# A change to a kernel

A Trainium2 kernel in Tile. Each change is traced through the code before it is run; then its result is given, and at the end why.

## The inputs

From the reference program:

~~~python
D_MODEL = 1024
BATCH = 1
SEQ = 512
DEPTH = 2
GRID_W = 64
CTX_LEN = 256
CONV_DIM = 512
CONV_K = 31
ML_HEADS = 4
ML_HEAD_DIM = 128
ML_DIM = ML_HEADS * ML_HEAD_DIM
ML_CHUNK = 128
MLA_HEADS = 8
QK_NOPE = 64
QK_ROPE = 32
V_HEAD = 64
Q_LORA = 768
KV_LORA = 256
ROPE_THETA = 10000.0
ROPE_FREQ = QK_ROPE // 4
MLA_SCALE = (QK_NOPE + QK_ROPE) ** -0.5
Q_BLOCK = 128
D_FF = 4 * D_MODEL
N_BRANCH = 3
LN_EPS = 1e-5
COLS = (2 * CONV_DIM, 3 * ML_DIM, ML_DIM, 4 * ML_HEADS, Q_LORA, KV_LORA, QK_ROPE, N_BRANCH * D_MODEL)
IN_SPLITS = tuple(int(s) for s in np.cumsum(COLS)[:-1])
N_IN = int(sum(COLS))
OFF_GIF = COLS[0] + COLS[1] + COLS[2]
kernel_name = 'hybrid_conv_mlstm_mla_block'
~~~

The reference program's inputs, by name, type and shape:

~~~text
x: float32 [1, 512, 1024]
c: float32 [1, 1024]
ctx: float32 [1, 256, 1024]
c_ctx: float32 [1024]
w_mod: float32 [2, 1024, 6144]
b_mod: float32 [2, 6144]
w_in: float32 [2, 1024, 7216]
b_in: float32 [2, 7216]
w_dw: float32 [2, 31, 512]
b_dw: float32 [2, 512]
conv_norm_g: float32 [2, 512]
conv_norm_b: float32 [2, 512]
w_conv_out: float32 [2, 512, 1024]
mlstm_norm_g: float32 [2, 512]
w_mlstm_out: float32 [2, 512, 1024]
q_norm_g: float32 [2, 768]
w_uq: float32 [2, 768, 768]
kv_norm_g: float32 [2, 256]
w_ukv: float32 [2, 256, 1024]
w_mla_out: float32 [2, 512, 1024]
w_out: float32 [2, 1024, 1024]
b_out: float32 [2, 1024]
ln1_g: float32 [2, 1024]
ln1_b: float32 [2, 1024]
w1: float32 [2, 1024, 4096]
b1: float32 [2, 4096]
w2: float32 [2, 4096, 1024]
b2: float32 [2, 1024]
ln2_g: float32 [2, 1024]
ln2_b: float32 [2, 1024]
~~~

## The kernel

This version passes the check below. Parts that the changes do not touch are left out, as marked.

~~~python
import math
import numpy as np
import concourse.bass as bass
import concourse.tile as tile
from concourse import mybir
F32 = mybir.dt.float32
F32R = mybir.dt.float32r
AF = mybir.ActivationFunctionType
OP = mybir.AluOpType
AX = mybir.AxisListType
L, D, S, SC = 2, 1024, 512, 256
T = S + SC
NT = T // 128
CD, CK, FF = 512, 31, 4096
MH = 4
AH, NOPE, ROPE, QK = 8, 64, 32, 96
QL, KVL = 768, 256
GRID_W, THETA = 64, 10000.0
EPS = 1e-5
ALPHA = (2 * L) ** 0.25
KSCALE = 128.0 ** -0.5
ASCALE = QK ** -0.5
BIG = 1e30
MT_VAL, MT_GATE, MT_K, MT_Q, MT_O, MT_CQ, MT_CKV, MT_G = 0, 4, 8, 12, 16, 20, 26, 28
N_MT = 52
VG0, VG1 = 272, 288
COLS = [("b_in", N_MT), ("b_mod", 48), ("w_dw", 4 * CK), ("b_dw", 4), ("cn_g", 4), ("cn_b", 4), ("ml_g", 4),
        ("qn_g", 6), ("kvn_g", 2), ("b_out", 8), ("ln1_g", 8), ("ln1_b", 8), ("b1", 32), ("b2", 8),
        ("ln2_g", 8), ("ln2_b", 8)]
OFF, _o = {}, 0
for _n, _w in COLS:
    OFF[_n] = _o
    _o += _w
N_COLS = _o
def build(tc, I, out, dbg=None):
    nc = tc.nc
    V, A, G, PE = nc.vector, nc.scalar, nc.gpsimd, nc.tensor
    from contextlib import ExitStack
    ctx = ExitStack()
    cp = ctx.enter_context(tc.tile_pool(name="const", bufs=1))
    wp = ctx.enter_context(tc.tile_pool(name="w", bufs=3))
    gp = ctx.enter_context(tc.tile_pool(name="gen", bufs=35))
    vp = ctx.enter_context(tc.tile_pool(name="v", bufs=12))
    mp = ctx.enter_context(tc.tile_pool(name="mw", bufs=8))
    sp = ctx.enter_context(tc.tile_pool(name="small", bufs=6))
    pp = ctx.enter_context(tc.tile_pool(name="psum", bufs=1, space=bass.MemoryType.PSUM))
    dp = ctx.enter_context(tc.tile_pool(name="dram", bufs=1, space=bass.MemoryType.DRAM))
    def slot(name, dt=F32):
        return gp.tile([128, T], dt, name=name, tag="s")
    def vtile(name):
        return vp.tile([128, 4, 129], F32, name=name, tag="v")
    def wtile(name):
        return mp.tile([128, 512], F32, name=name, tag="m")
    def pg():
        return pp.tile([128, T], F32, name="pg", tag="g", bufs=2)
    def pt():
        return pp.tile([128, 512], F32, name="pt", tag="t", bufs=4)
    def load(src, n):
        t = wp.tile([128, 1152], F32, name="wr", tag="wr")
        nc.sync.dma_start(t[:, :n], src)
        return t[:, :n]
    def mload(src):
        n = src.shape[1]
        t = mp.tile([128, 512], F32, name="ml", tag="m")
        nc.sync.dma_start(t[:, :n], src)
        return t[:, :n]
    def small(n, name, bufs=6):
        return sp.tile([128, n], F32, name=name, bufs=bufs)
    cst = cp.tile([128, 640], F32, name="cst")
    ident, mask_f, mask_b = cst[:, 0:128], cst[:, 128:256], cst[:, 256:384]
    sel_f, sel_b = cst[:, 384:512], cst[:, 512:640]
    cc = cp.tile([128, 8, 2], F32, name="cc")
    nc.sync.dma_start(cc, I["cvec"])
    rope_t = cp.tile([128, 4, 2, ROPE], F32, name="rope_t")
    cols = [cp.tile([128, N_COLS], F32, name=f"cols{l}") for l in range(L)]
    ones = cp.tile([128, 1], F32, name="ones")
    G.memset(ones, 1.0)
    mhalf = cp.tile([128, 4], F32, name="mhalf")
    G.memset(mhalf, -0.5)
    def col(l, name, i):
        o = OFF[name] + i
        return cols[l][:, o:o + 1]
    def colv(l, name, n):
        return cols[l][:, OFF[name]:OFF[name] + n]
    def late_loads():
        nc.sync.dma_start(cols[1], I["cols"][1])
        nc.sync.dma_start(rope_t, I["rope"])
    sil = cp.tile([128, 8, 32], F32, name="sil")
    G.memset(sil, 0.0)
    ct = small(16, "ct", 1)
    A.activation(ct, cc.rearrange("p a b -> p (a b)"), AF.Tanh, scale=0.5)
    ch = small(16, "ch", 1)
    V.tensor_scalar(ch, cc.rearrange("p a b -> p (a b)"), 0.5, None, op0=OP.mult)
    V.scalar_tensor_tensor(sil[:, :, 0:2], ct.rearrange("p (a b) -> p a b", b=2), 1.0,
                           ch.rearrange("p (a b) -> p a b", b=2), op0=OP.add, op1=OP.mult)
    MC = [cp.tile([128, 48, 2], F32, name=f"mod{l}") for l in range(L)]
    def mod_pieces(l, r, order=((0, 1, 2, 3),)):
        for gs in order:
            ps = pt()
            for k in range(8):
                for i, g in enumerate(gs):
                    w = wtile("wm")
                    c0 = r * 2048 + g * 512
                    nc.sync.dma_start(w, I["w_mod"][l, k * 128:(k + 1) * 128, c0:c0 + 512])
                    PE.matmul(ps[32 * i:32 * i + 32, :], sil[:, k, :], w, start=(k == 0), stop=(k == 7),
                              tile_position=(0, 32 * i))
                    if i % 2:
                        yield
            ng = len(gs)
            rows = wtile("modrows")
            A.copy(rows[:32 * ng], ps[:32 * ng])
            p2 = pt()
            for t in range(4):
                PE.transpose(p2[:, t * 32 * ng:(t + 1) * 32 * ng], rows[:32 * ng, t * 128:(t + 1) * 128],
                             ident[:32 * ng, :32 * ng])
            o = OFF["b_mod"] + r * 16
            st = gs[1] - gs[0]
            gsl = slice(gs[0], gs[-1] + 1, st)
            V.tensor_tensor(MC[l][:, r * 16:(r + 1) * 16, :].rearrange("p (g t) v -> p g t v", g=4)[:, gsl],
                            p2[:, :128 * ng].rearrange("p (t g j) -> p g t j", t=4, g=ng)[:, :, :, 0:2],
                            cols[l][:, o:o + 16].rearrange("p (g t o) -> p g t o", g=4, o=1)[:, gsl]
                            .to_broadcast([128, ng, 4, 2]), op=OP.add)
    def bc2(ap):
        n = ap.shape[1]
        return ap.rearrange("p (n o) -> p n o", o=1).to_broadcast([128, n, 2])
    def pcol(name):
        return cp.tile([128, 8, 2], F32, name=name)
    def affine(l, name, g, b, sc, sh):
        p, q = pcol(name + "p"), pcol(name + "q")
        V.scalar_tensor_tensor(p, sc, 1.0, bc2(g), op0=OP.add, op1=OP.mult)
        V.scalar_tensor_tensor(q, sc, 1.0, bc2(b), op0=OP.add, op1=OP.mult)
        V.tensor_tensor(q, q, sh, op=OP.add)
        return p, q
    def plan():
        for l in range(L):
            ng = 3 if l < L - 1 else 2
            fm = lambda i, e=V: (("fm", l, i), I["w_in_fm"][l, i], 1024, e)
            k4 = lambda nm, i: ((nm, l, i), I[nm][l, i], 1024, V)
            for j in range(4):
                yield fm(MT_VAL + j)
                yield fm(MT_GATE + j)
            for i, m in enumerate((VG0, VG0, VG1, VG1)):
                yield ("w_vg", l, i), I["w_vg"][l, i, :, :4 * m], 4 * m, V
            for i in range(MT_K, MT_K + 8):
                yield fm(i)
            for i in range(MT_G, MT_G + 24):
                yield fm(i, G)
            for i in range(MT_O, MT_O + 4):
                yield fm(i, G)
            for nm in ("w_co", "w_mo"):
                for i in range(4):
                    yield k4(nm, i)
            for i in (MT_CKV, MT_CKV + 1, *range(MT_CQ, MT_CQ + 6)):
                yield fm(i)
            for i in range(2):
                yield k4("w_ukv", i)
            for i in range(4):
                yield ("w_uq", l, i), I["w_uq"][l, i], 1152, V
            for i in range(4):
                yield k4("w_ao", i)
            for _ in range(ng):
                for i in range(8):
                    yield k4("w_out", i)
            for f in range(8):
                for j in range(4):
                    yield k4("w1", 4 * f + j)
                for _ in range(ng if f == 7 else 1):
                    for i in range(4):
                        yield ("w2", l, f, i), I["w2"][l, f, i], 1024, V
    LOOK = 2
    todo, staged = plan(), []
    def ahead(k):
        while len(staged) < k:
            p = next(todo, None)
            if p is None:
                return
            staged.append((p[0], wload(*p[1:])))
    def wget(*key):
        ahead(1)
        k, w = staged.pop(0)
        assert k == key, (k, key)
        ahead(LOOK)
        return w
    def wload(src, n, eng):
        r = wp.tile([128, 1152], F32, name="wr", tag="wr")
        nc.sync.dma_start(r[:, :n], src)
        h = wp.tile([128, 1152], F32R, name="wh", tag="wh")
        lo = wp.tile([128, 1152], F32R, name="wl", tag="wl")
        A.copy(h[:, :n], r[:, :n])
        eng.tensor_sub(lo[:, :n], r[:, :n], h[:, :n])
        return h, lo
    def mm3(ps, hs, ls, xh, xl, first, last):
        PE.matmul(ps, hs, xh, start=first, stop=False)
        PE.matmul(ps, hs, xl, start=False, stop=False)
        PE.matmul(ps, ls, xh, start=False, stop=last)
    def split(name, src, n):
        h, lo = slot(name + "h", F32R), slot(name + "l", F32R)
        A.copy(h[:, :n], src)
        V.tensor_sub(lo[:, :n], src, h[:, :n])
        return h, lo
    def gemm(w, koff, nk, act, spec):
        ps = pg()
        if isinstance(spec, int):
            spec = [(0, 512, 0), (512, spec, 512)][:1 + (spec > 512)]
        for c0, c1, o in spec:
            for k in range(nk):
                a, b = (koff + k) * 128, (koff + k + 1) * 128
                mm3(ps[:, o:o + c1 - c0], w[0][:, a:b], w[1][:, a:b], act[k][0][:, c0:c1], act[k][1][:, c0:c1],
                    k == 0, k == nk - 1)
        return ps
    def ln_groups(src, nk, groups, emit, base=0):
        for tts in groups:
            ns = []
            for tt in tts:
                c0 = tt * 128 - base
                pss, st = [], small(12, "st")
                for hf in range(nk // 4):
                    ps = pt()
                    for i in range(4):
                        PE.transpose(ps[:, i * 128:(i + 1) * 128], src[hf * 4 + i][:, c0:c0 + 128], ident)
                    V.bn_stats(st[:, hf * 6:(hf + 1) * 6], ps)
                    pss.append(ps)
                mv = small(2, "mv")
                V.bn_aggr(mv, st[:, :6 * (nk // 4)])
                rs = small(2, "rs")
                V.tensor_scalar(rs[:, 0:1], mv[:, 1:2], EPS, None, op0=OP.add)
                G.tensor_tensor(rs[:, 0:1], rs[:, 0:1], mhalf[:, 0:1], op=OP.pow)
                V.scalar_tensor_tensor(rs[:, 1:2], mv[:, 0:1], -1.0, rs[:, 0:1], op0=OP.mult, op1=OP.mult)
                row = []
                for ps in pss:
                    n = wtile("ln")
                    A.activation(n, ps, AF.Identity, bias=rs[:, 1:2], scale=rs[:, 0:1])
                    row.append(n)
                ns.append(row)
            if emit is None:
                yield tts, ns
                continue
            c0, c1 = tts[0] * 128, tts[-1] * 128 + 128
            for k in range(nk):
                ps = pt()
                for i, tt in enumerate(tts):
                    PE.transpose(ps[:, i * 128:(i + 1) * 128],
                                 ns[i][k // 4][:, (k % 4) * 128:(k % 4 + 1) * 128], ident)
                emit(k, c0, c1, ps[:, :c1 - c0])
        return
    def ln_fm(src, nk, groups, emit, base=0):
        for _ in ln_groups(src, nk, groups, emit, base):
            pass
    mods = iter(())
    def pull(k):
        for _ in range(k):
            next(mods, None)
    xs_dram = dp.tile([8, 128, T], F32, name="xs_dram")
    z_dram = dp.tile([3, 8, 128, T], F32, name="z_dram")
    from itertools import chain
    GX, GC = [0, 1, 2, 3], [4, 5]
    one_sc = pcol("one_sc")
    u = []
    xin = []
    for hf in range(2):
        pieces = mod_pieces(0, 0, ((hf, 2 + hf),))
        for _ in range(8):
            next(pieces)
        if not hf:
            nc.sync.dma_start(cst, I["consts"])
            nc.sync.dma_start(cols[0], I["cols"][0])
        next(pieces, None)
        for k in range(4 * hf, 4 * hf + 4):
            t = slot("x0")
            nc.sync.dma_start(t, I["xc"][k])
            xin.append(t)
            if k < 2:
                ahead(k + 1)
        k4 = slice(4 * hf, 4 * hf + 4)
        V.tensor_scalar(one_sc[:, k4], MC[0][:, 8 + 4 * hf:12 + 4 * hf, :], 1.0, None, op0=OP.add)
        for k in range(4 * hf, 4 * hf + 4):
            x0 = xin[k]
            uf = slot("uf")
            for v, (c0, c1) in enumerate(((0, S), (S, T))):
                A.activation(uf[:, c0:c1], x0[:, c0:c1], AF.Identity, bias=MC[0][:, k, v:v + 1],
                             scale=one_sc[:, k, v:v + 1])
            u.append(split("u", uf, T))
    late_loads()
    hbin = []
    for l in range(L):
        t = cp.tile([128, N_MT], F32, name=f"hbin{l}")
        V.tensor_scalar(t, colv(l, "b_in", N_MT), 0.5, None, op0=OP.mult)
        hbin.append(t)
    kb, bg = [], []
    for l in range(L):
        t = cp.tile([128, 4], F32, name=f"kb{l}")
        V.tensor_scalar(t, colv(l, "b_in", N_MT)[:, MT_K:MT_K + 4], KSCALE, None, op0=OP.mult)
        kb.append(t)
        t = cp.tile([128, 8], F32, name=f"bg{l}")
        V.tensor_tensor(t, colv(l, "b_in", N_MT)[:, MT_CQ:MT_CQ + 8], colv(l, "qn_g", 8), op=OP.mult)
        bg.append(t)
    hcn = []
    for l in range(L):
        t = cp.tile([128, 8], F32, name=f"hcn{l}")
        V.tensor_scalar(t, colv(l, "cn_g", 8), 0.5, None, op0=OP.mult)
        hcn.append(t)
    for l in range(L):
        full = l < L - 1
        n = T if full else S
        groups = [GX, GC] if full else [GX]
        qts = sum(groups, [])
        segs = [(0, S), (S, T)] if full else [(0, S)]
        tg_ = [([0, 1], 0, 0, 256), ([2, 3], 0, 256, 512)] + ([(GC, 1, S, T)] if full else [])
        split_spec = [(a, b, a) for _, _, a, b in tg_]
        if l == 0:
            mods = chain(mod_pieces(0, 1), mod_pieces(0, 2))
        B = lambda i: col(l, "b_in", i)
        HB = lambda i: hbin[l][:, i:i + 1]
        resid = I["xc"] if l == 0 else xs_dram
        def win(i, cols_n):
            return gemm(wget("fm", l, i), 0, 8, u, cols_n)
        bvg = cp.tile([128, VG0 + VG1], F32, name=f"bvg{l}", tag="bvg")
        nc.sync.dma_start(bvg, I["b_vg"][l:l + 1, :].to_broadcast([128, VG0 + VG1]))
        hc, ca = [], []
        for j in range(4):
            ps = win(MT_VAL + j, n)
            val = slot("val")
            A.activation(val[:, :n], ps[:, :n], AF.Identity, bias=HB(MT_VAL + j), scale=0.5)
            ps = win(MT_GATE + j, n)
            tg = slot("tg")
            A.activation(tg[:, :n], ps[:, :n], AF.Tanh, bias=HB(MT_GATE + j), scale=0.5)
            h = slot("hc")
            V.scalar_tensor_tensor(h[:, :n], tg[:, :n], 1.0, val[:, :n], op0=OP.add, op1=OP.mult)
            hc.append(h)
            pull(4)
        def conv_taps():
            for j in range(4):
                acc = slot("ca")
                ca.append(acc)
                wd = lambda t: col(l, "w_dw", j * CK + t)
                h = hc[j]
                V.tensor_scalar(acc[:, :n], h[:, :n], wd(15), col(l, "b_dw", j), op0=OP.mult, op1=OP.add)
                for d in [x for i in range(1, 16) for x in (-i, i)]:
                    for s0, s1 in ((0, S), (S, n)):
                        if s1 <= s0:
                            continue
                        a, b = max(s0, s0 - d), min(s1, s1 - d)
                        V.scalar_tensor_tensor(acc[:, a:b], h[:, a + d:b + d], wd(15 + d), acc[:, a:b],
                                               op0=OP.mult, op1=OP.add)
                    yield
        taps = conv_taps()
        def some_taps(k):
            for _ in range(k):
                next(taps, None)
        vt = []
        for tt in range(NT):
            t = vtile("vt")
            G.memset(t[:, :, 128:129], 1.0)
            vt.append(t)
        gt = slot("gt").rearrange("p (t j) -> p t j", t=NT)
        G.memset(gt, 0.0)
        kr = cp.tile([128, NT, ROPE], F32, name=f"kr{l}", tag="kr")
        for hf, w_n in ((0, VG0), (1, VG1)):
            ws = [wget("w_vg", l, hf * 2 + q) for q in range(2)]
            for tt in range(NT):
                ps = pg()
                t0 = tt * 128
                for k in range(8):
                    wh, wl = ws[k // 4]
                    a, b = (k % 4) * w_n, (k % 4 + 1) * w_n
                    uh, ul = u[k]
                    o = ps[:, :w_n]
                    PE.matmul(o, uh[:, t0:t0 + 128], wh[:, a:b], start=(k == 0), stop=False)
                    PE.matmul(o, uh[:, t0:t0 + 128], wl[:, a:b], start=False, stop=False)
                    PE.matmul(o, ul[:, t0:t0 + 128], wh[:, a:b], start=False, stop=(k == 7))
                bo = hf * VG0
                V.tensor_tensor(vt[tt][:, 2 * hf:2 * hf + 2, 0:128], ps[:, 0:256].rearrange("p (h d) -> p h d", h=2),
                                bvg[:, bo:bo + 256].rearrange("p (h d) -> p h d", h=2), op=OP.add)
                if hf == 0:
                    V.tensor_tensor(gt[:, tt, :].rearrange("p (g j) -> p g j", g=4)[:, :, 0:4],
                                    ps[:, 256:272].rearrange("p (g j) -> p g j", g=4),
                                    bvg[:, 256:272].rearrange("p (g j) -> p g j", g=4), op=OP.add)
                else:
                    V.tensor_tensor(kr[:, tt, :], ps[:, 256:288], bvg[:, VG0 + 256:VG0 + 288], op=OP.add)
        R = slot("rows")
        for tts in ([0, 1, 2, 3], [4, 5]):
            ps = pt()
            for i, tt in enumerate(tts):
                PE.transpose(ps[:, i * 128:(i + 1) * 128], gt[:, tt, :], ident)
            c0, c1 = tts[0] * 128, tts[-1] * 128 + 128
            A.copy(R[:, c0:c1], ps[:, :c1 - c0])
        r36 = slice(0, 36)
        li, fr = R[r36], R[64:100]
        lf = slot("lf")[r36]
        ab = slot("ab")[r36]
        A.activation(ab, fr, AF.Abs)
        A.activation(ab, ab, AF.Exp, scale=-1.0)
        ln = slot("lnr")[r36]
        A.activation(ln, ab, AF.Ln, bias=1.0)
        nd = slot("ndr")[r36]
        V.tensor_scalar(nd, ab, 1.0, None, op0=OP.add)
        V.scalar_tensor_tensor(nd, nd, 1.0, ab, op0=OP.subtract, op1=OP.subtract)
        V.tensor_scalar(lf, fr, 0.0, None, op0=OP.min)
        V.tensor_sub(lf, lf, ln)
        V.tensor_tensor(lf, lf, nd, op=OP.add)
        bc = ab
        zero = nd
        V.memset(zero, 0.0)
        for tt in range(NT):
            a, b = tt * 128, tt * 128 + 128
            V.tensor_tensor_scan(bc[0:4, a:b], lf[0:4, a:b], zero[0:4, a:b], 0.0, op0=OP.add, op1=OP.add)
            rv = slice(b - 1, a - 1 if a else None, -1)
            V.tensor_tensor_scan(bc[32:36, rv], lf[32:36, rv], zero[32:36, rv], 0.0, op0=OP.add, op1=OP.add)
        m = ln
        V.memset(m, 0.0)
        V.tensor_tensor_scan(m[0:4, S:T], lf[0:4, S:T], li[0:4, S:T], 0.0, op0=OP.add, op1=OP.max)
        V.tensor_tensor_scan(m[0:4, 0:S], lf[0:4, 0:S], li[0:4, 0:S], m[0:4, T - 1:T], op0=OP.add, op1=OP.max)
        V.tensor_tensor_scan(m[32:36, ::-1], lf[32:36, ::-1], li[32:36, ::-1], 0.0, op0=OP.add, op1=OP.max)
        mprev = small(NT, "mprev", 1)[r36]
        V.memset(mprev, 0.0)
        V.tensor_copy(mprev[0:4, 5:6], m[0:4, 639:640])
        V.tensor_copy(mprev[0:4, 0:1], m[0:4, 767:768])
        V.tensor_copy(mprev[0:4, 1:4], m[0:4, 127:511:128])
        V.tensor_copy(mprev[32:36, 0:5], m[32:36, 128:768:128])
        g_ = li
        V.tensor_sub(g_, li, bc)
        M_ = bc
        V.tensor_sub(M_, m, bc)
        mlast = small(NT, "mlast", 1)[r36]
        V.memset(mlast, 0.0)
        V.tensor_copy(mlast[0:4, :], M_[0:4, 127:768:128])
        V.tensor_copy(mlast[32:36, :], M_[32:36, 0:768:128])
        def chunks(ap):
            return ap.rearrange("p (t j) -> p t j", t=NT)
        def cbc(ap):
            return ap.rearrange("p (t o) -> p t o", o=1).to_broadcast([36, NT, 128])
        A_ = lf
        V.tensor_tensor(chunks(A_), cbc(mprev), chunks(M_), op=OP.subtract)
        A.activation(A_, A_, AF.Exp)
        W_ = zero
        V.tensor_tensor(chunks(W_), chunks(g_), cbc(mlast), op=OP.subtract)
        A.activation(W_, W_, AF.Exp)
        E_ = m
        A.activation(E_, m, AF.Exp, scale=-1.0)
        kinds = {}
        for name, src in (("g", g_), ("M", M_), ("A", A_), ("W", W_), ("E", E_)):
            ps = pt()
            for tt in range(NT):
                PE.transpose(ps[:, tt * 36:(tt + 1) * 36], src[:, tt * 128:(tt + 1) * 128], ident[r36, r36])
            c = cp.tile([128, NT, 2, 4], F32, name=f"col{name}{l}", tag=f"col{name}")
            pv = ps[:, :NT * 36].rearrange("p (t j) -> p t j", t=NT)
            for d in range(2):
                A.copy(c[:, :, d, :], pv[:, :, 32 * d:32 * d + 4])
            kinds[name] = c
        ast = cp.tile([128, 2, NT, 4], F32, name=f"ast{l}", tag="ast")
# ... lines 451 to 468 left out
        cst_ = [cp.tile([128, 4, 129], F32, name=f"cs{l}{d}", tag=f"cs{d}") for d in range(2)]
        order = ([4, 5, 0, 1, 2, 3], [5, 4, 3, 2, 1, 0])
        hacc = {}
        ht = [None] * 4
        def mstep(j, d):
            tt = order[d][j]
            c0, c1 = tt * 128, tt * 128 + 128
            if tt in qts:
                ps = pt()
                for h in range(MH):
                    PE.transpose(ps[:, h * 128:(h + 1) * 128],
                                 kinds["M"][:, tt, d, h:h + 1].to_broadcast([128, 128]), ident)
                dm = wtile("dm")
                msk = (mask_f, mask_b)[d]
                V.tensor_tensor(dm.rearrange("p (h s) -> p h s", h=4), ps.rearrange("p (h s) -> p h s", h=4),
                                msk[:, None, :].to_broadcast([128, 4, 128]), op=OP.add)
                for h in range(MH):
                    A.activation(dm[:, h * 128:(h + 1) * 128], dm[:, h * 128:(h + 1) * 128], AF.Exp,
# ... lines 487 to 490 left out
                P = wtile("P")
                V.tensor_tensor(P, dm, ps, op=OP.mult)
                ndt = mp.tile([128, 4, 129], F32, name="ndt", tag="m")
# ... lines 494 to 502 left out
                for hp in range(2):
# ... lines 504 to 511 left out
                    else:
                        V.tensor_copy(o, pv)
                rd = small(4, "rd")
                V.scalar_tensor_tensor(rd, ndt[:, :, 128], -1.0, ndt[:, :, 128], op0=OP.mult, op1=OP.max)
                V.tensor_tensor(rd, rd, kinds["E"][:, tt, d, :], op=OP.max)
                V.reciprocal(rd, rd)
                rb = rd.rearrange("p (h o) -> p h o", o=1).to_broadcast([128, 4, 128])
                if tt not in hacc:
                    hacc[tt] = vtile("hacc")
                    V.tensor_tensor(hacc[tt][:, :, 0:128], ndt[:, :, 0:128], rb, op=OP.mult)
# ... lines 522 to 525 left out
            if j < NT - 1:
                ps = pt()
                for h in range(MH):
                    PE.transpose(ps[:, h * 128:(h + 1) * 128], kT[h][:, c0:c1], ident)
                kw = wtile("kw")
                V.tensor_tensor(kw.rearrange("p (h d) -> p h d", h=4), ps.rearrange("p (h d) -> p h d", h=4),
                                kinds["W"][:, tt, d, :].rearrange("p (h o) -> p h o", o=1)
                                .to_broadcast([128, 4, 128]), op=OP.mult)
                for hp in range(2):
                    ps = pt()
# ... lines 536 to 546 left out
        def mnorm(tt):
            hv = hacc[tt]
            st = small(24, "mst", 3)
            mv = small(8, "mmv", 3)
            for h in range(MH):
                V.bn_stats(st[:, h * 6:(h + 1) * 6], hv[:, h, 0:128])
                V.bn_aggr(mv[:, 2 * h:2 * h + 2], st[:, h * 6:(h + 1) * 6])
            rs = small(4, "mrs", 3)
            V.tensor_scalar(rs, mv.rearrange("p (h s) -> p h s", s=2)[:, :, 1], EPS, None, op0=OP.add)
            G.tensor_tensor(rs, rs, mhalf, op=OP.pow)
# ... lines 557 to 563 left out
        def gate(b, mt):
            ps = win(MT_G + b * 8 + mt, n)
            t = slot("gt_")
            A.activation(t[:, :n], ps[:, :n], AF.Tanh, bias=HB(MT_G + b * 8 + mt), scale=0.5)
            return t
        sa = []
        def conv_emit(k, c0, c1, ps):
            w_ = c1 - c0
            if c0 == 0:
                sa.append((slot("sah", F32R), slot("sal", F32R)))
            th, y = wtile("th"), wtile("y")
            A.activation(th[:, :w_], ps, AF.Tanh, bias=hcn[l][:, 4 + k:5 + k], scale=hcn[l][:, k:k + 1])
            V.tensor_scalar(y[:, :w_], ps, hcn[l][:, k:k + 1], hcn[l][:, 4 + k:5 + k], op0=OP.mult, op1=OP.add)
            V.scalar_tensor_tensor(y[:, :w_], th[:, :w_], 1.0, y[:, :w_], op0=OP.add, op1=OP.mult)
            A.copy(sa[k][0][:, c0:c1], y[:, :w_])
            V.tensor_sub(sa[k][1][:, c0:c1], y[:, :w_], sa[k][0][:, c0:c1])
        for b in range(3):
            for mt in range(8):
                g = gate(b, mt)
                nc.sync.dma_start(z_dram[b, mt, :, :n], g[:, :n])
                some_taps(6)
                if b * 8 + mt == 20:
# ... lines 586 to 593 left out
        def merge(b, wname, act):
            for mp2 in range(4):
                w = wget(wname, l, mp2)
                for i in range(2):
                    mt = 2 * mp2 + i
                    ps = gemm(w, 4 * i, 4, act, n)
                    for c0, c1 in segs:
                        g = mload(z_dram[b, mt, :, c0:c1])
                        V.scalar_tensor_tensor(g, g, 1.0, ps[:, c0:c1], op0=OP.add, op1=OP.mult)
                        if b:
                            z0 = mload(z_dram[b - 1, mt, :, c0:c1])
                            G.tensor_tensor(g, g, z0, op=OP.add)
                        nc.sync.dma_start(z_dram[b, mt, :, c0:c1], g)
        for h in range(MH):
            t = slot("ht")
            for tts in groups:
                ps = pt()
                for i, tt in enumerate(tts):
                    PE.transpose(ps[:, i * 128:(i + 1) * 128], hnorm[tt][:, h, 0:128], ident)
                c0, c1 = tts[0] * 128, tts[-1] * 128 + 128
                V.scalar_tensor_tensor(t[:, c0:c1], ot[h][:, c0:c1], 1.0, ps[:, :c1 - c0], op0=OP.add, op1=OP.mult)
# ... lines 615 to 618 left out
        def latent(mt0, nt, gname, nn, scale):
# ... lines 620 to 633 left out
            r = cp.tile([128, NT], F32, name=f"r{gname}{l}", tag=f"r{gname}")
# ... lines 635 to 638 left out
            V.tensor_scalar(r[:, :ntt], ps[:, :ntt], scale ** -2 / (128 * nt), EPS * scale ** -2, op0=OP.mult, op1=OP.add)
            G.tensor_tensor(r[:, :ntt], r[:, :ntt], mhalf[:, 0:1].to_broadcast([128, ntt]), op=OP.pow)
            return act, r
        ckv, rkv = latent(MT_CKV, 2, "kvn_g", T, 1.0)
        cq, rq = latent(MT_CQ, 6, "qn_g", n, ASCALE)
        def rope(x, tt, nh):
            y = sp.tile([128, nh * ROPE], F32, name="ropey", bufs=2)
            yv = y.rearrange("p (h a s f) -> p h a s f", h=nh, a=2, s=2)
            c = rope_t[:, tt, 0, :]
            s_ = rope_t[:, tt, 1, :].rearrange("p (a s f) -> p a s f", a=2, s=2)
            for s in range(2):
                for a in range(2):
                    lo = a * 16 + (1 - s) * 8
                    V.tensor_tensor(yv[:, :, a, s, :], x[:, :, lo:lo + 8],
                                    s_[:, a, s, :][:, None, :].to_broadcast([128, nh, 8]), op=OP.mult)
            V.tensor_tensor(x, x, c[:, None, :].to_broadcast([128, nh, ROPE]), op=OP.mult)
            V.tensor_tensor(x, x, y.rearrange("p (h f) -> p h f", h=nh), op=OP.add)
        def head_T(raw, tts, h, name):
            hi, lo = slot(name + "h", F32R), slot(name + "l", F32R)
            for g4 in (tts[0:4], tts[4:6]):
                if not g4:
                    continue
                ps = pt()
                for i, tt in enumerate(g4):
                    PE.transpose(ps[:QK, i * 128:(i + 1) * 128], raw[tt][:, h * QK:(h + 1) * QK], ident)
                c0, c1 = g4[0] * 128, g4[-1] * 128 + 128
                A.copy(hi[:QK, c0:c1], ps[:QK, :c1 - c0])
                V.tensor_sub(lo[:QK, c0:c1], ps[:QK, :c1 - c0], hi[:QK, c0:c1])
            return hi, lo
        kraw, va = [], []
        for tt in range(NT):
# ... lines 670 to 672 left out
            G.tensor_copy(t.rearrange("p (h f) -> p h f", h=AH)[:, :, NOPE:QK],
                          kr[:, tt:tt + 1, :].to_broadcast([128, AH, ROPE]))
            kraw.append(t)
        for hf in range(2):
            w = wget("w_ukv", l, hf)
            for tt in range(NT):
# ... lines 679 to 689 left out
                else:
                    t = vp.tile([128, 512], F32, name="va", tag="v")
# ... lines 692 to 694 left out
        def prep(pr, i, what):
            h = 2 * pr + i
            heads[what, h] = head_T(qraw, qts, h, "qh") if what == "q" else head_T(kraw, list(range(NT)), h, "kh")
# ... lines 698 to 700 left out
        for hf in range(2):
# ... lines 702 to 722 left out
        for pr in range(AH // 2):
            bl = []
            for tts, k0, k1 in [([0, 1], 0, NT), ([2, 3], 0, NT)] + ([([4, 5], 4, NT)] if full else []):
                B_ = Block()
                B_.pr, B_.tts, B_.k0, B_.nk, B_.left, B_.pts, B_.last = pr, tts, k0, k1 - k0, 4, None, False
                bl.append(B_)
            st = [[(B_, i, qi) for i in range(2) for qi in range(2)] for B_ in bl]
            order = st[0] + ([x for p in zip(st[1], st[2]) for x in p] if full else st[1])
            steps += [(pr, x) for x in order]
        def score(x):
            B_, i, qi = x
            qh, kh = heads["q", 2 * B_.pr + i], heads["k", 2 * B_.pr + i]
            tt = B_.tts[qi]
            ps, off = (pg(), 0) if B_.k0 == 0 else (pt(), 512)
            for c0, c1 in (((0, 512), (512, T)) if B_.k0 == 0 else ((512, T),)):
                mm3(ps[:, c0 - off:c1 - off], qh[0][:QK, tt * 128:tt * 128 + 128], qh[1][:QK, tt * 128:tt * 128 + 128],
                    kh[0][:QK, c0:c1], kh[1][:QK, c0:c1], True, True)
            return ps[:, :B_.nk * 128]
        def softmax(x, sv):
            B_, i, qi = x
            if B_.pts is None:
                B_.pts = [[(mp, vp)[h].tile([128, 2, 256], F32, name="PT", tag="mv"[h]) for _ in range(B_.nk // 2)]
                          for h in range(2)]
                B_.rc = small(4, "rc")
            w_ = B_.nk * 128
            mx = small(2, "mx")
            V.reduce_max(mx[:, 0:1], sv, axis=AX.X, negate=True)
            P = slot("Pa")
# ... lines 751 to 753 left out
        def turn(x, P):
            B_, i, qi = x
            for k4 in range(0, B_.nk, 4):
                kk = min(4, B_.nk - k4)
                p2 = pt()
                for y in range(kk):
                    PE.transpose(p2[:, y * 128:(y + 1) * 128], P[:, (k4 + y) * 128:(k4 + y + 1) * 128], ident)
                for y in range(0, kk, 2):
                    dst = B_.pts[i][(k4 + y) // 2][:, :, qi * 128:(qi + 1) * 128]
                    src = p2[:, y * 128:(y + 2) * 128].rearrange("p (k q) -> p k q", k=2)
                    if y == 0:
                        A.copy(dst, src)
                    else:
                        V.tensor_copy(dst, src)
            B_.left -= 1
        def values(B_):
            po = pt()
            for k in range(B_.nk):
                for i in range(2):
                    h = 2 * B_.pr + i
                    PE.matmul(po[64 * i:64 * i + 64, :256], va[B_.k0 + k][:, h * 64:h * 64 + 64],
                              B_.pts[i][k // 2][:, k % 2, :], start=(k == 0), stop=(k == B_.nk - 1),
                              tile_position=(0, 64 * i))
            p3 = pt()
            for y in range(4):
                PE.transpose(p3[:, y * 128:(y + 1) * 128], B_.rc[:, y:y + 1].to_broadcast([128, 128]), ident)
            rb = wtile("rb")
            for i in range(2):
                A.copy(rb[64 * i:64 * i + 64, :256], p3[64 * i:64 * i + 64, i * 256:(i + 1) * 256])
            c0, c1 = B_.tts[0] * 128, B_.tts[-1] * 128 + 128
            V.tensor_tensor(ofs[B_.pr][:, c0:c1], po[:, :256], rb[:, :256], op=OP.mult)
        AHEAD = 2
        per = len(steps) // (AH // 2)
        scores = {}
        for i in range(AHEAD):
            scores[i] = score(steps[i][1])
        due = None
        for i, (pr, x) in enumerate(steps):
            if i % per == 0:
                ofs.append(slot("of"))
            P = softmax(x, scores.pop(i))
            if pr + 1 < AH // 2 and i % per in (1, 2, 3, 4):
                prep(pr + 1, (i % per - 1) // 2, "kq"[(i % per - 1) % 2])
            if i + AHEAD < len(steps):
                scores[i + AHEAD] = score(steps[i + AHEAD][1])
            if due is not None:
                values(due)
                due = None
# ... lines 802 to 806 left out
        oT = [split("o", t[:, :n], n) for t in oT]
        mc = MC[l]
        g1h, gb1 = pcol(f"g1h{l}"), pcol(f"gb1{l}")
        V.tensor_scalar(g1h, mc[:, 16:24, :], 0.5, None, op0=OP.mult)
        V.tensor_tensor(gb1, mc[:, 16:24, :], bc2(colv(l, "b_out", 8)), op=OP.mult)
        up, uq = affine(l, f"u2{l}", colv(l, "ln1_g", 8), colv(l, "ln1_b", 8), mc[:, 32:40, :], mc[:, 24:32, :])
        ag, ab2 = cp.tile([128, 8], F32, name=f"ag{l}"), pcol(f"ab{l}")
# ... lines 814 to 816 left out
        def packed(m):
            ts = [slot("zp", F32R) for _ in range((m + 2) // 3)]
            return [ts[i // 3][:, i % 3 * 256:(i % 3 + 1) * 256] for i in range(m)]
        zg = []
        for _, _, c0, c1 in tg_:
# ... lines 822 to 826 left out
        for mp2 in range(4):
            w = wget("w_ao", l, mp2)
            for i in range(2):
                mt = 2 * mp2 + i
                ps = gemm(w, 4 * i, 4, oT, n)
                for (_, _, c0, c1), zz in zip(tg_, zg):
# ... lines 833 to 835 left out
                    V.tensor_tensor(g, g, z0, op=OP.add)
                    A.copy(zz[mt][0], g)
                    V.tensor_sub(zz[mt][1], g, zz[mt][0])
        parts = [(0, 0, S), (1, S, T)][:len(groups)]
        acc = [None] * 8
        u2 = [None] * 8
        def norm1(k, c0, c1, ps):
            v = 0 if c0 < S else 1
            if c0 == 0:
                acc[k] = slot("acc")
                u2[k] = (slot("u2h", F32R), slot("u2l", F32R))
            uf = slot("uf")
            V.tensor_scalar(uf[:, c0:c1], ps, up[:, k, v:v + 1], uq[:, k, v:v + 1], op0=OP.mult, op1=OP.add)
            A.copy(u2[k][0][:, c0:c1], uf[:, c0:c1])
            G.tensor_sub(u2[k][1][:, c0:c1], uf[:, c0:c1], u2[k][0][:, c0:c1])
            A.activation(acc[k][:, c0:c1], ps, AF.Identity, bias=ab2[:, k, v:v + 1], scale=ag[:, k:k + 1])
        for (tts, v, c0, c1), zz in zip(tg_, zg):
            w_ = c1 - c0
            if w_ == 512:
                ts_ = [vp.tile([128, 512], F32, name="t1", tag="v") for _ in range(8)]
            else:
                tp = [vp.tile([128, 512], F32, name="t1", tag="v") for _ in range(4)]
# ... lines 858 to 864 left out
        if full:
            mods = chain(*[mod_pieces(l + 1, r) for r in range(3)])
        FB, NF = 4, 8
        for f in range(NF):
# ... lines 869 to 889 left out
        if full:
            nmc = MC[l + 1]
            np_, nq_ = affine(l + 1, f"u1{l}", colv(l, "ln2_g", 8), colv(l, "ln2_b", 8), nmc[:, 8:16, :], nmc[:, 0:8, :])
        def last_w2(v, c0, c1):
            for mp2 in range(4):
                w = wget("w2", l, NF - 1, mp2)
                for i in range(2):
                    mt = 2 * mp2 + i
                    ps = gemm(w, 4 * i, 4, hid, [(c0, c1, 0)])
                    V.scalar_tensor_tensor(acc[mt][:, c0:c1], ps[:, :c1 - c0], mc[:, 40 + mt, v:v + 1],
                                           acc[mt][:, c0:c1], op0=OP.mult, op1=OP.add)
        if full:
            u = [None] * 8
            def norm2(k, c0, c1, ps):
                v = 0 if c0 < S else 1
                if c0 == 0:
                    u[k] = (slot("uh", F32R), slot("ul", F32R))
                if v == 0:
                    xn = slot("xn")
                    A.activation(xn[:, c0:c1], ps, AF.Identity, bias=col(l, "ln2_b", k), scale=col(l, "ln2_g", k))
                    nc.sync.dma_start(xs_dram[k, :, c0:c1], xn[:, c0:c1])
                uf = slot("uf")
                V.tensor_scalar(uf[:, c0:c1], ps, np_[:, k, v:v + 1], nq_[:, k, v:v + 1], op0=OP.mult, op1=OP.add)
                A.copy(u[k][0][:, c0:c1], uf[:, c0:c1])
                G.tensor_sub(u[k][1][:, c0:c1], uf[:, c0:c1], u[k][0][:, c0:c1])
            for tts, v, c0, c1 in tg_:
                last_w2(v, c0, c1)
                ln_fm(acc, 8, [tts], norm2)
        else:
            gb = []
            for i in range(2):
                for hf in range(2):
                    t = slot("gb")
                    nc.sync.dma_start(t[:, :512], I["ln2_row"][i:i + 1, hf * 512:(hf + 1) * 512].to_broadcast([128, 512]))
                    gb.append(t)
            for gi, (gtt, v, c0, c1) in enumerate(tg_):
                last_w2(v, c0, c1)
                for tts, ns in ln_groups(acc, 8, [gtt], None):
                    for tt, row in zip(tts, ns):
                        for hf in range(2):
                            o = hf * 512
                            e1 = V if gi and hf == 0 else G
                            e2 = V if gi else G
                            e1.tensor_tensor(row[hf], row[hf], gb[hf][:, :512], op=OP.mult)
                            e2.tensor_tensor(row[hf], row[hf], gb[2 + hf][:, :512], op=OP.add)
                            nc.sync.dma_start(out[tt * 128:(tt + 1) * 128, o:o + 512], row[hf])
    ctx.close()
def _kmaj(w, m):
    k, mm = w.shape
    return np.ascontiguousarray(w.reshape(k // 128, 128, mm // m, m).transpose(2, 1, 0, 3)).reshape(mm // m, 128, -1)
def pack(inp):
# ... lines 941 to 943 left out
    o["cvec"] = np.ascontiguousarray(np.stack([a["c"][0], a["c_ctx"]], -1).reshape(8, 128, 2).transpose(1, 0, 2))
    o["w_mod"] = np.ascontiguousarray(a["w_mod"])
    w = a["w_in"]
    c = np.cumsum([0, 2 * CD, 3 * 512, 512, 16, QL, KVL, ROPE, 3 * D])
# ... lines 948 to 959 left out
    for l in range(L):
        for hf, ii in ((0, i0), (1, i1)):
            ww = w[l][:, ii].reshape(2, 4, 128, len(ii)).transpose(0, 2, 1, 3).reshape(2, 128, -1)
            vg[l, 2 * hf:2 * hf + 2, :, :ww.shape[2]] = ww
    o["w_vg"] = vg
    o["b_vg"] = np.ascontiguousarray(b[:, np.concatenate([i0, i1])])
    src = {"b_in": b[:, fidx], "b_mod": a["b_mod"], "b_dw": a["b_dw"], "cn_g": a["conv_norm_g"],
           "cn_b": a["conv_norm_b"], "ml_g": a["mlstm_norm_g"], "qn_g": a["q_norm_g"], "kvn_g": a["kv_norm_g"],
           "b_out": a["b_out"], "ln1_g": a["ln1_g"], "ln1_b": a["ln1_b"], "b1": a["b1"], "b2": a["b2"],
           "ln2_g": a["ln2_g"], "ln2_b": a["ln2_b"]}
    cols = np.zeros((L, 128, N_COLS), np.float32)
    for name, n in COLS:
        if name == "w_dw":
            v = a["w_dw"].transpose(0, 2, 1).reshape(L, 4, 128, CK).transpose(0, 2, 1, 3).reshape(L, 128, 4 * CK)
        else:
            v = src[name].reshape(L, n, 128).transpose(0, 2, 1)
        cols[:, :, OFF[name]:OFF[name] + n] = v
    o["cols"] = cols
    def k512(name):
        ww = a[name]
        return np.ascontiguousarray(ww.reshape(L, 4, 128, 4, 2, 128).transpose(0, 3, 2, 4, 1, 5)).reshape(L, 4, 128, 1024)
# ... lines 981 to 986 left out
    o["ln2_row"] = np.ascontiguousarray(np.stack([a["ln2_g"][L - 1], a["ln2_b"][L - 1]]))
    o["consts"] = consts()
    o["rope"] = rope_tables()
    return {k: np.ascontiguousarray(v, dtype=np.float32) for k, v in o.items()}
def consts():
    i = np.arange(128)
    r = np.zeros((128, 640), np.float32)
    r[:, 0:128] = np.eye(128)
    r[:, 128:256] = np.where(i[:, None] > i[None, :], BIG, 0)
    r[:, 256:384] = np.where(i[:, None] < i[None, :], BIG, 0)
    r[127, 384:512] = 1
    r[0, 512:640] = 1
    return r
def rope_tables():
    f = np.float32
    rows = S // GRID_W
    rr, cc = np.meshgrid(np.arange(rows, dtype=f), np.arange(GRID_W, dtype=f), indexing="ij")
    inv = (f(THETA) ** (-np.arange(8, dtype=f) / f(8))).astype(f)
    ang = (np.stack([rr.reshape(-1), cc.reshape(-1)], -1)[..., None] * inv).astype(f)
    cos, sin = np.cos(ang), np.sin(ang)
    t = np.zeros((S, 2, 2, 2, 8), f)
    t[:, 0, :, 0], t[:, 0, :, 1] = cos, cos
    t[:, 1, :, 0], t[:, 1, :, 1] = -sin, sin
    return np.ascontiguousarray(t.reshape(4, 128, 2, ROPE).transpose(1, 0, 2, 3))
def kernel(**inputs):
    import concourse.bacc as bacc
    from concourse.bass_utils import run_bass_kernel_spmd
    arrays = pack(inputs)
    nc = bacc.Bacc("TRN2", target_bir_lowering=False, num_devices=1)
    aps = {k: nc.dram_tensor(k, v.shape, F32, kind="ExternalInput").ap() for k, v in arrays.items()}
    out = nc.dram_tensor("out", (S, D), F32, kind="ExternalOutput").ap()
    with tile.TileContext(nc) as tc:
        build(tc, aps, out)
    r = run_bass_kernel_spmd(nc, [arrays], core_ids=[0])
    return r.results[0]["out"].reshape(1, S, D)
~~~

## The check

Each version is built for the chip and then run in the instruction-level simulator with its race detector on. The run must end, and the outputs must be finite and agree with the reference within bounds. A version can fail by a data race, a semaphore race, a deadlock, NaN or inf, wrong values, a read of memory that it has not written, or a refusal by the build. The simulator fills memory that was never written with NaN and refuses most reads of bytes that still belong to an earlier tile. Tile gives a tile its slot at its first write; tiles of one tag take their slots in the order in which the code first writes them, while other ready work may be reordered; a deadlock over slots is found when the kernel is built.

## Change 1, to the kernel above

~~~diff
--- before.py
+++ after.py
@@ -94,32 +94,27 @@
     V.scalar_tensor_tensor(sil[:, :, 0:2], ct.rearrange("p (a b) -> p a b", b=2), 1.0,
                            ch.rearrange("p (a b) -> p a b", b=2), op0=OP.add, op1=OP.mult)
     MC = [cp.tile([128, 48, 2], F32, name=f"mod{l}") for l in range(L)]
-    def mod_pieces(l, r, order=((0, 1, 2, 3),)):
-        for gs in order:
+    def mod_pieces(l, r, chunks=(0, 1, 2, 3)):
+        for g in chunks:
             ps = pt()
             for k in range(8):
-                for i, g in enumerate(gs):
-                    w = wtile("wm")
-                    c0 = r * 2048 + g * 512
-                    nc.sync.dma_start(w, I["w_mod"][l, k * 128:(k + 1) * 128, c0:c0 + 512])
-                    PE.matmul(ps[32 * i:32 * i + 32, :], sil[:, k, :], w, start=(k == 0), stop=(k == 7),
-                              tile_position=(0, 32 * i))
-                    if i % 2:
-                        yield
-            ng = len(gs)
-            rows = wtile("modrows")
-            A.copy(rows[:32 * ng], ps[:32 * ng])
+                w = wtile("wm")
+                c0 = r * 2048 + g * 512
+                nc.sync.dma_start(w, I["w_mod"][l, k * 128:(k + 1) * 128, c0:c0 + 512])
+                for t in range(4):
+                    PE.matmul(ps[32 * t:32 * t + 32, :128], sil[:, k, :], w[:, t * 128:(t + 1) * 128],
+                              start=(k == 0), stop=(k == 7), tile_position=(0, 32 * t))
+                if k % 2:
+                    yield
+            rows = small(128, "modrows", 2)
+            A.copy(rows, ps[:, :128])
             p2 = pt()
-            for t in range(4):
-                PE.transpose(p2[:, t * 32 * ng:(t + 1) * 32 * ng], rows[:32 * ng, t * 128:(t + 1) * 128],
-                             ident[:32 * ng, :32 * ng])
-            o = OFF["b_mod"] + r * 16
-            st = gs[1] - gs[0]
-            gsl = slice(gs[0], gs[-1] + 1, st)
-            V.tensor_tensor(MC[l][:, r * 16:(r + 1) * 16, :].rearrange("p (g t) v -> p g t v", g=4)[:, gsl],
-                            p2[:, :128 * ng].rearrange("p (t g j) -> p g t j", t=4, g=ng)[:, :, :, 0:2],
-                            cols[l][:, o:o + 16].rearrange("p (g t o) -> p g t o", g=4, o=1)[:, gsl]
-                            .to_broadcast([128, ng, 4, 2]), op=OP.add)
+            PE.transpose(p2[:, :128], rows, ident)
+            o = OFF["b_mod"] + r * 16 + 4 * g
+            V.tensor_tensor(MC[l][:, r * 16 + 4 * g:r * 16 + 4 * g + 4, :],
+                            p2[:, :128].rearrange("p (t j) -> p t j", t=4)[:, :, 0:2],
+                            cols[l][:, o:o + 4].rearrange("p (t o) -> p t o", o=1).to_broadcast([128, 4, 2]),
+                            op=OP.add)
     def bc2(ap):
         n = ap.shape[1]
         return ap.rearrange("p (n o) -> p n o", o=1).to_broadcast([128, n, 2])
@@ -258,7 +253,7 @@
     u = []
     xin = []
     for hf in range(2):
-        pieces = mod_pieces(0, 0, ((hf, 2 + hf),))
+        pieces = mod_pieces(0, 0, (hf, 2 + hf))
         for _ in range(8):
             next(pieces)
         if not hf:
~~~

### Trace

1. The diff, hunk by hunk.
   - The signature changes from `order=((0, 1, 2, 3),)`, a tuple of groups, to `chunks=(0, 1, 2, 3)`, a tuple of single chunks.
   - The loop now takes one 512-column chunk `g` per trip. It uses one `pt()` tile (tag "t", 4 bufs), one `wm` tile per k (tag "m"), and four matmuls into quadrants `32 * t` over columns 0:128.
   - `yield` moves from `if i % 2` to `if k % 2`.
   - `modrows` moves from tag "m" to `small(128, "modrows", 2)` in pool `small`. The copy is now [128, 128].
   - Four transposes become one, `PE.transpose(p2[:, :128], rows, ident)`, with the whole `ident` as operand.
   - The add into `MC[l]` covers four columns, with offset `r * 16 + 4 * g` in both `MC` and `cols`.
   - The caller passes `(hf, 2 + hf)` instead of `((hf, 2 + hf),)`.

2. Matmul layout. For r=0, g=0, k=0, `w` is [128, 512] from columns 0:512. The matmul for t=0 writes `ps[0:32, :128]` from `w[:, 0:128]`, and t=3 writes `ps[96:128, :128]` from `w[:, 384:512]`. The stationary operand `sil[:, k, :]` is [128, 32], so M=32 matches each column tile, and output starts 0, 32, 64 and 96 match `tile_position=(0, 32 * t)`. Could one t's start flag clear another's sum? The Trainium skill's PSUM page says a `first_mm` clears the bank only over the 32-partition quadrants the matmul writes. The four groups sit in four quadrants, so each accumulates its own k=0 to 7. All are column tiles of one row tile (row 0), so the row-tile collision does not arise.

3. Epilogue indexing. `rows` is [128, 128]: partition 32t+j, column c. It is written whole by `A.copy(rows, ps[:, :128])`. The transpose gives `p2[c, 32t + j]`. The view `(t j)` with t=4 gives j=32, and `[:, :, 0:2]` keeps the two values v. The destination is `MC[:, r*16 + 4g + t, v]`. Before, the destination was index (g, t) of a 4×4 grid at r*16, which is the same position 4g+t. For r=2, g=3 the slice is 44:48 of 48, which is in bounds. The bias `cols[l][:, o:o + 4]` broadcasts to [128, 4, 2], matching. The add has one PSUM input and one SBUF input, which is legal for VectorE.

4. Names and space. Does the parameter `chunks` collide with the later `def chunks(ap)`? The parameter is local to the generator, so it does not. Pool `small` gains 2 × 512 B = 1 KiB per partition; tag "m" keeps its slot size and count. That growth is small.

5. Yield count. The old call with four groups gave two yields per k, 16 per r. The new one gives four per chunk (k=1, 3, 5, 7), and 4 × 4 = 16. The old call with group `(hf, 2 + hf)` gave one yield per k, 8 in all, and the new call gives 4 + 4 = 8. The totals agree, so `next(pieces)` eight times raises no StopIteration. Where the yields fall relative to the epilogues still has to be traced.

6. The first call, hf=0, run by hand against
   `for _ in range(8): next(pieces)` followed by `nc.sync.dma_start(cst, I["consts"])` and `nc.sync.dma_start(cols[0], I["cols"][0])`.
   - Calls 1 to 4 stop at chunk 0, k=1, 3, 5 and 7.
   - Call 5 resumes after k=7 of chunk 0 and leaves the k loop. It emits `A.copy(rows, ps[:, :128])`, then `PE.transpose(p2[:, :128], rows, ident)`, then the add that reads `cols[l][:, o:o + 4]`. Only then does it start chunk 2 and stop at its k=1.
   - Calls 6 to 8 stop at chunk 2, k=3, 5 and 7.
   - Only now does the caller emit the loads of `cst` and `cols[0]`.
   - The ninth `next(pieces, None)` emits chunk 2's epilogue, after the loads.

7. Who writes `ident` before call 5? `ident` is `cst[:, 0:128]`. Ahead of this point the code writes `cc` by DMA, `ones`, `mhalf` and `sil` by memset, and `ct`, `ch` and `sil` by compute. The printed code holds one write of `cst`, the DMA in `if not hf:`, and it is traced after the transpose. The same holds for `cols[0]`: its only write is the next DMA, while the add of chunk 0 reads `cols[0]` at `OFF["b_mod"]` = 52, columns 52:56.

8. Could scheduling place the loads ahead of the reads? Dependencies are recorded in the order in which the code traces instructions. At the transpose there is no earlier write of `cst` to depend on; the later DMA is a write after that read and is held behind it. So no schedule gives chunk 0's transpose the identity. The tile does not even have a slot yet, since the slot comes at the first write.

9. Was this so before? The old version had a single group `(0, 2)` for hf=0. Its eight yields all came inside the k loop (i=1 on each k), and its only epilogue ran on the ninth `next`, after both loads. Splitting the group moved one epilogue ahead of the loads.

10. Remaining places. For hf=1, both loads precede the call, so chunks 1 and 3 read written bytes. Later calls for layer 0 and layer 1 run after `late_loads()`, which writes `cols[1]`. Ahead of the hf=0 `one_sc`, `MC[0][:, 8:12]` comes from chunk 2, whose epilogue is emitted by the ninth call. The left-out lines of latent, merge, mnorm, mstep, pack and softmax do not enter into this.

11. Weighing. The layout, indices, zero regions and yield totals hold. One fault is certain on every schedule: chunk 0's transpose reads `cst`, and its add reads `cols[0]`, before either has any write. NaN or a refusal would be consequences of that same read, which is met first. The forecast is failure by a read of memory that was never written.

Verdict before the run: it reads memory that it has not written, or goes out of bounds (chance of passing: 3 in 100).

### Result

The version read memory that it had not written, or went out of bounds.

~~~text
RuntimeError: Attempt to read data for sbuf tensor cst_78 (id: 6) accessed memory that's uninitialized
~~~

## Trying a fix

Steps 6 and 7 found it: `cst_78` is the tile `cst`, read by chunk 0's transpose through `ident`. Both loads must be emitted after the fourth `next(pieces)` and before the fifth; moving only `cst` would leave the same slip on `cols[0]`.

~~~diff
--- before.py
+++ after.py
@@ -255,9 +255,9 @@
     for hf in range(2):
         pieces = mod_pieces(0, 0, (hf, 2 + hf))
-        for _ in range(8):
+        for i in range(8):
+            if not hf and i == 4:
+                nc.sync.dma_start(cst, I["consts"])
+                nc.sync.dma_start(cols[0], I["cols"][0])
             next(pieces)
-        if not hf:
-            nc.sync.dma_start(cst, I["consts"])
-            nc.sync.dma_start(cols[0], I["cols"][0])
         next(pieces, None)
         for k in range(4 * hf, 4 * hf + 4):
~~~

With `i == 4`, both writes precede the fifth `next(pieces)`, so chunk 0's transpose and add depend on them. No tile, byte or yield is added: two loads only move ahead of chunk 2's weights. The failing version was already built and reached the simulator, which speaks for its space and slots. What remains is a later numerical or slot fault that the early stop hid or the new order causes; the quadrants and indices of the trace make that unlikely. Chance of passing: 92 in 100.

The patched version passed the check.

The run confirms that the moved loads cure the fault in simulation; the patched version was not run on a chip. The change is kept whole. Given up is only the later issue of the two loads, now ahead of chunk 2's weight loads. The try's "must be emitted after the fourth" is false: the loads need only precede the fifth call. The two moves were not tested apart.

## Why change 1 failed

The rule comes from the code's emission order and the message: a read emitted before its only write gets no dependency on it. Before the change the one group `(0, 2)` kept all eight yields inside its k loop, which held its epilogue back to the ninth call. A chip would be harmed (not run): leftover bytes would serve as identity and bias for four columns of `MC[0]`.

The trace in hindsight. The forecast was right, by the true cause. Step 6 decided it by counting four yields per chunk, and step 7 closed it by finding the single write. Recounted: 8 yields in all for the two chunks, 16 for four, `OFF["b_mod"]` = 52, columns 52:56, slice 44:48 for r=2, g=3; these hold. Step 1 is false in one detail that did not affect the forecast: a trip takes two `pt()` tiles, `ps` and `p2`, not one. Step 5's "four groups" is wrong too: the old default call had one group of four chunks; its count of 16 yields holds.

The message names only `cst`, and no instruction; that the transpose is the reader rests on the code. The early read of `cols[0]` was never shown by a run; the patched version does not have it, as its load moved too. The pass also agrees with the layout and zero-region findings of steps 2 and 3, in simulation. The cause does not lean on left-out lines.

To carry over. When a generator is split into smaller pieces and its caller advances it by a fixed count, recount which call emits each epilogue, and check that the load of every constant it reads is emitted before that read; an unchanged total of yields does not show this.
